# A change to a kernel

A Trainium2 kernel in Tile. Each change is traced through the code before it is run; then its result is given, and at the end why.

## The inputs

From the reference program:

~~~python
D_MODEL = 1024
BATCH = 1
SEQ = 512
DEPTH = 1
D_MIX = D_MODEL
HEAD_SIZE = 64
RWKV_DIM = D_MIX // 2
RWKV_HEADS = RWKV_DIM // HEAD_SIZE
POOL_DIM = D_MIX - RWKV_DIM
POOL_WINDOWS = (2, 4, 8, 16)
POOL_GROUPS = len(POOL_WINDOWS)
POOL_GROUP_DIM = POOL_DIM // POOL_GROUPS
DECAY_LORA = max(32, int(round(1.8 * D_MODEL ** 0.5 / 32)) * 32)
AAA_LORA = max(32, int(round(1.8 * D_MODEL ** 0.5 / 32)) * 32)
GATE_LORA = max(32, int(round(0.6 * D_MODEL ** 0.8 / 32)) * 32)
N_DIR = 2
RWKV_IN = 3 * RWKV_DIM + N_DIR * DECAY_LORA + N_DIR * AAA_LORA + GATE_LORA
D_IN = RWKV_IN + POOL_DIM
RWKV_SPLITS = (RWKV_DIM, 2 * RWKV_DIM, 3 * RWKV_DIM,
               3 * RWKV_DIM + N_DIR * DECAY_LORA,
               3 * RWKV_DIM + N_DIR * DECAY_LORA + N_DIR * AAA_LORA)
GN_EPS = 64e-5
RMS_EPS = 1e-5
N_KEYS = 128
N_EXPERTS = N_KEYS * N_KEYS
PEER_HEADS = 8
PEER_TOPK = 16
PEER_QDIM = 256
PEER_KHALF = PEER_QDIM // 2
PEER_BLOCK = 128
DEPTH_2 = 2
CHUNK = 64
def setup_inputs(seed=0):
    out = dict(first_inputs(seed))
    for name, value in second_inputs(seed + 1).items():
        if name != "x":
            out[name + "_2"] = value
    return out
def setup_inputs(seed=0):
    import zlib
    import numpy as np
    out = dict(_drawn_inputs(seed))
    spreads = {}
    factors = {'mem_norm_2': 8.0,
     'gla_gate_b_2': 3.506,
     'gla_out_norm_2': 13.565,
     'mem_qk_norm_2': 8.0,
     'conv_b_2': 2.848}
    for name, (base, spread) in spreads.items():
        noise = np.random.default_rng([zlib.crc32(name.encode()), seed]).standard_normal(out[name].shape)
        drawn = base * np.exp(spread * noise) if base else spread * noise
        out[name] = __import__('jax').numpy.asarray(drawn.astype(out[name].dtype))
    for name, factor in factors.items():
        out[name] = (out[name] * factor).astype(out[name].dtype)
    return out
~~~

## The kernel

This version passes the check below. Parts that the changes do not touch are left out, as marked.

~~~python
from contextlib import ExitStack
import math
import numpy as np
import concourse.bass as bass
import concourse.tile as tile
from concourse import mybir
F32 = mybir.dt.float32
F32R = mybir.dt.float32r
BF16 = mybir.dt.bfloat16
U32 = mybir.dt.uint32
AF = mybir.ActivationFunctionType
ALU = mybir.AluOpType
AX = mybir.AxisListType
PSUM = bass.MemoryType.PSUM
D = 1024
S = 512
NT = 4
KD = D // 128
# ... lines 19 to 22 left out
    return np.concatenate(out, axis=1)
# ... lines 24 to 29 left out
        self.parts, self.at, self.n = [], {}, 0
# ... lines 31 to 36 left out
        self.at[name] = self.n
        self.n += c
    def array(self):
        return np.concatenate(self.parts, axis=1)
def layout1(i):
# ... lines 42 to 75 left out
    lv = np.zeros((64, 2, 64), f)
# ... lines 77 to 91 left out
    at, n, parts = {}, 0, []
    for k, v in c.items():
        at[k] = (n, v.shape[1])
# ... lines 95 to 100 left out
def mm3(nc, out, l, r, start, stop):
    nc.tensor.matmul(out=out, lhsT=l[0], rhs=r[0], start=start, stop=False)
    nc.tensor.matmul(out=out, lhsT=l[0], rhs=r[1], start=False, stop=False)
    nc.tensor.matmul(out=out, lhsT=l[1], rhs=r[0], start=False, stop=stop)
# ... lines 105 to 108 left out
    V = nc.vector
# ... lines 110 to 112 left out
    V.reciprocal(out=r, in_=r)
    V.tensor_tensor(out=t, in0=m, in1=r, op=ALU.mult)
    V.scalar_tensor_tensor(out=t, in0=t, scalar=-0.5, in1=r, op0=ALU.mult, op1=ALU.mult)
    V.scalar_tensor_tensor(out=t, in0=t, scalar=1.5, in1=r, op0=ALU.add, op1=ALU.mult)
# ... lines 117 to 126 left out
def transpose_split(g, xn, hT, tb, ps, tag):
    nc = g.nc
    for h in range(2):
        pt = ps.tile([128, 4, 128], F32, tag=tag, name="ptr")
# ... lines 131 to 133 left out
def norm_hT(g, w_row, eps, hT, ps, tag, src=None, side="left", tiles=range(4)):
    nc, tc = g.nc, g.tc
    rt = dict(side=side, reuse_waits="tile")
    with tc.tile_pool(name="nrmw", bufs=1, **rt) as pw, tc.tile_pool(name="nrm", bufs=2, **rt) as p, \
            tc.tile_pool(name="nrms", bufs=4, **rt) as small:
        wbc = pw.tile([128, D], F32, name="wbc")
        nc.sync.dma_start(out=wbc, in_=w_row.partition_broadcast(128))
        for tb in tiles:
# ... lines 142 to 171 left out
def mixer(g, I):
    nc, tc = g.nc, g.tc
    V, A, G = nc.vector, nc.scalar, nc.gpsimd
    es = ExitStack()
    with es:
# ... lines 177 to 181 left out
        at, ca = g.at["pv1"], g.at["cst1"]
# ... lines 183 to 191 left out
        V.tensor_tensor(out=c0, in0=pvt[:, at["mu0"]:at["mu0"] + 16], in1=pvt[:, at["mu1"]:at["mu1"] + 16], op=ALU.add)
        V.tensor_scalar(out=c0, in0=c0, scalar1=-1.0, scalar2=1.0, op0=ALU.mult, op1=ALU.add)
        w.oka = kp.tile([128, 4], F32, name="oka")
        V.tensor_scalar(out=w.oka, in0=pvt[:, at["k_a"]:at["k_a"] + 4], scalar1=-1.0, scalar2=1.0, op0=ALU.mult, op1=ALU.add)
# ... lines 196 to 202 left out
        w.ps = es.enter_context(tc.tile_pool(name="w_ps", bufs=2, space=PSUM))
        w.pi = es.enter_context(tc.tile_pool(name="w_pi", bufs=2, space=PSUM))
        w.pr = es.enter_context(tc.tile_pool(name="w_pr", bufs=1, space=PSUM))
        mid = es.enter_context(ExitStack())
        with ExitStack() as tmp, tc.tile_pool(name="m_h", bufs=1, side="right") as hp, tc.tile_pool(name="m_w", bufs=WINB, side="right") as wp, \
                tc.tile_pool(name="m_ps", bufs=3, space=PSUM) as pm:
# ... lines 209 to 222 left out
            with tc.tile_pool(name="m_t", bufs=1, side="right") as tp:
# ... lines 224 to 230 left out
                for b in ORDER:
# ... lines 232 to 244 left out
                    if b < 16:
# ... lines 246 to 275 left out
                        if 10 <= b < 14:
# ... lines 277 to 280 left out
                            for d, src in ((0, dst), (1, vr)):
                                pt = w.pr.tile([128, 4, 128], F32, tag="r", name="ptr")
# ... lines 283 to 336 left out
        rt = dict(side="right", reuse_waits="tile")
# ... lines 338 to 345 left out
        w.pc = es.enter_context(tc.tile_pool(name="w_pc", bufs=1, space=PSUM, reuse_waits="tile"))
# ... lines 347 to 373 left out
        for tb in range(NT):
            acc[0, tb] = (w.ps, w.pi)[tb // 2].tile([128, S], F32, tag="pi"[tb // 2], name="acc")
        out_terms(0, early, True, False)
        for tb in range(3):
# ... lines 378 to 384 left out
        for tb in range(NT):
# ... lines 386 to 392 left out
        for tb in range(NT):
            nc.sync.dma_start(out=g.x[:, tb], in_=I["x"][tb * 128:(tb + 1) * 128, :])
            for half in range(2):
                xs = g.x[:, tb, half * 512:(half + 1) * 512]
# ... lines 397 to 409 left out
RAWB, WINB = 2, 3
def wkv_keys(g, w, h, kt, kk):
    nc = g.nc
    V, A = nc.vector, nc.scalar
# ... lines 414 to 416 left out
        V.tensor_scalar(out=kk[:, jj], in0=kt[:, jj], scalar1=w.col("k_k", j), scalar2=None, op0=ALU.mult)
        sq = w.e.tile([128, S], F32, tag="u2", name="sq")
        A.activation(out=sq, in_=kk[:, jj], func=AF.Square)
        p = w.ps.tile([128, S], F32, tag="p", name="p")
        nc.tensor.matmul(out=p, lhsT=w.bo, rhs=sq, start=True, stop=True)
        V.tensor_scalar(out=m[:, jj], in0=p, scalar1=1e-24, scalar2=None, op0=ALU.max)
# ... lines 423 to 425 left out
    V.tensor_tensor(out=kk, in0=kk, in1=r, op=ALU.mult)
    for jj in range(2):
        nc.sync.dma_start(out=g.rkk[2 * h + jj, :, 2], in_=kk[:, jj])
def wkv_set(g, w, j, pool, apool, bpool):
    P = Ctx()
# ... lines 431 to 437 left out
def wkv_load(g, w, j, pool, apool):
    P = wkv_set(g, w, j, pool, apool, w.b)
# ... lines 440 to 443 left out
def wkv_terms(g, w, j, spill=None):
    nc = g.nc
    V, A, G = nc.vector, nc.scalar, nc.gpsimd
    tp, ps, col = w.e, w.ps, w.col
    P = None if spill is not None else wkv_set(g, w, j, w.p, w.a, tp)
# ... lines 449 to 461 left out
    A.activation(out=y0, in_=sg, func=AF.Exp, scale=-CE)
    u = tp.tile([128, 2, S], F32, tag="u", name="u")
    A.activation(out=u, in_=y0, func=AF.Ln)
    W = tp.tile([128, 2, S], F32, tag="W", name="W")
    for d in range(2):
        V.scalar_tensor_tensor(out=u[:, d], in0=sg[:, d], scalar=CE, in1=u[:, d], op0=ALU.mult, op1=ALU.add)
        V.scalar_tensor_tensor(out=sg[:, d], in0=u[:, d], scalar=1.0, in1=y0[:, d], op0=ALU.subtract, op1=ALU.mult, reverse0=True)
        G.tensor_copy(out=w.w1[:, d, ::64], in_=sg[:, d, ::64])
        G.memset(sg[:, d, ::64], 0.0)
        V.tensor_tensor_scan(out=W[:, d], data0=sg[:, d], data1=w.w1[:, d], initial=0.0, op0=ALU.mult, op1=ALU.add)
    A.activation(out=u, in_=W, func=AF.Ln)
    A.activation(out=u, in_=u, func=AF.Exp, scale=-1.0)
    kd, bT = sg, a
    for d in range(2):
        A.activation(out=kd[:, d], in_=a[:, d], func=AF.Identity, scale=col("k_a", j), bias=w.oka[:, j:j + 1])
        G.tensor_tensor(out=kd[:, d], in0=k[d], in1=kd[:, d], op=ALU.mult)
        G.tensor_tensor(out=bT[:, d], in0=kk[d], in1=a[:, d], op=ALU.mult)
    for d in range(2):
        V.tensor_tensor(out=y0[:, d], in0=W[:, d], in1=u[:, d], op=ALU.mult)
        V.scalar_tensor_tensor(out=y0[:, d], in0=y0[:, d], scalar=2.0, in1=u[:, d], op0=ALU.subtract, op1=ALU.mult, reverse0=True)
    G.tensor_copy(out=w.WC[j], in_=W[:, :, 63::64])
# ... lines 483 to 486 left out
        V.scalar_tensor_tensor(out=AR[:, :, 1:64], in0=k3[:, :, 1:], scalar=-1.0, in1=W3[:, :, 0:63], op0=ALU.mult, op1=ALU.mult)
        V.tensor_scalar(out=AR[:, :, 0], in0=k3[:, :, 0], scalar1=-1.0, scalar2=None, op0=ALU.mult)
# ... lines 489 to 492 left out
        (G if d else V).tensor_tensor(out=AR[:, :, 64:128], in0=chunks(r[d]), in1=W3, op=ALU.mult)
# ... lines 494 to 497 left out
    G.tensor_tensor(out=s, in0=kd[:, 0], in1=kd[:, 1, ::-1], op=ALU.add)
    V.scalar_tensor_tensor(out=s, in0=r[0], scalar=col("r_k", j), in1=s, op0=ALU.mult, op1=ALU.mult)
    p = ps.tile([128, S], F32, tag="p", name="p")
    nc.tensor.matmul(out=p, lhsT=w.bo, rhs=s, start=True, stop=True)
    A.activation(out=s, in_=p, func=AF.Copy)
# ... lines 503 to 506 left out
    V, A = nc.vector, nc.scalar
# ... lines 508 to 521 left out
def wkv_inverse(g, w, P):
    nc = g.nc
    V, A, G = nc.vector, nc.scalar, nc.gpsimd
    ps, ip, mp = w.pi, w.i, w.m
# ... lines 526 to 533 left out
    X = ip.tile([128, 16, 16], F32, tag="X", name="X")
# ... lines 535 to 540 left out
        V.tensor_tensor(out=pr[:, 0:t, 0:t], in0=X[:, 0:t, t:t + 1].rearrange("p s o -> p o s").to_broadcast([128, t, t]),
                        in1=Tb[:, 0:t, 0:t].rearrange("p s c -> p c s"), op=ALU.mult)
        V.tensor_reduce(out=Tb[:, t, 0:t], in_=pr[:, 0:t, 0:t], axis=AX.X, op=ALU.add)
    Tt = ip.tile([128, 16, 16], F32, tag="Tt", name="Tt")
    G.tensor_copy(out=Tt, in_=Tb.rearrange("p s t -> p t s"))
# ... lines 546 to 558 left out
    for lv in range(2):
# ... lines 560 to 575 left out
def wkv_chain(g, w, P):
    nc = g.nc
    V, A, G = nc.vector, nc.scalar, nc.gpsimd
    pc, j = w.pc, P.j
    E = [slice(0, 64), slice(64, 128)]
    P.oT = w.g.tile([128, S], F32, tag="oT", name="oT", bufs=2)
    po = Z = None
# ... lines 583 to 586 left out
    for i in range(8):
        if i % 4 == 0:
            Z = w.z.tile([128, 4, 2, 2, 64], F32, tag="Z", name="Z")
# ... lines 590 to 597 left out
            po = pc.tile([128, 2, 4, 64], F32, tag="o", name="o")
# ... lines 599 to 608 left out
        for e, q in enumerate(E):
            for d in range(2):
                nc.tensor.matmul(out=po[q, d, i % 4], lhsT=z[q, e, d], rhs=P.AR[d][q, i, 64:128], start=(i % 4 == 0 and d == 0), stop=False)
# ... lines 612 to 630 left out
        for e, q in enumerate(E):
            for d in range(2):
                nc.tensor.matmul(out=po[q, d, i % 4], lhsT=z[:, e, d], rhs=P.sc[:, d, i, e, 64:128],
                                 start=False, stop=(i % 4 == 3 and d == 1))
        if i == 3:
            A.activation(out=P.oT[:, 0:256], in_=po[:, 0], func=AF.Copy)
            A.activation(out=P.oT[:, :255:-1].rearrange("p (c t) -> p c t", c=4), in_=po[:, 1], func=AF.Copy)
        elif i == 7:
            f = P.oT[:, 256:512].rearrange("p (c t) -> p c t", c=4)
            b = P.oT[:, 255::-1].rearrange("p (c t) -> p c t", c=4)
            V.tensor_tensor(out=f, in0=po[:, 0], in1=f, op=ALU.add)
            V.tensor_tensor(out=b, in0=po[:, 1], in1=b, op=ALU.add)
def wkv_out(g, w, P):
    nc = g.nc
    V, A, G = nc.vector, nc.scalar, nc.gpsimd
    ps, tp, j, o = w.pr, w.g, P.j, P.oT
# ... lines 647 to 652 left out
    G.tensor_tensor(out=bn, in0=bn, in1=vt, op=ALU.mult)
    p = ps.tile([128, S], F32, tag="r", name="p")
    nc.tensor.matmul(out=p, lhsT=w.bo, rhs=o, start=True, stop=True)
    V.scalar_tensor_tensor(out=o, in0=p, scalar=-1.0 / 64, in1=o, op0=ALU.mult, op1=ALU.add)
    m = tp.tile([128, S], F32, tag="m", name="m")
    A.activation(out=m, in_=o, func=AF.Square)
    p = ps.tile([128, S], F32, tag="r", name="p")
    nc.tensor.matmul(out=p, lhsT=w.bo, rhs=m, start=True, stop=True)
    V.tensor_scalar(out=m, in0=p, scalar1=1.0 / 64, scalar2=64e-5, op0=ALU.mult, op1=ALU.add)
# ... lines 662 to 664 left out
    V.tensor_tensor(out=r, in0=o, in1=r, op=ALU.mult)
    A.activation(out=r, in_=r, func=AF.Identity, scale=w.col("lnw", j), bias=w.col("lnb", j))
    V.tensor_tensor(out=r, in0=r, in1=bn, op=ALU.add)
    V.tensor_tensor(out=r, in0=r, in1=gt, op=ALU.mult)
# ... lines 669 to 679 left out
def layout2(i):
# ... lines 681 to 694 left out
    at, n, parts = {}, 0, []
    for k, v in c.items():
        at[k] = (n, v.shape[1])
        n += v.shape[1]
        parts.append(v)
    o["cst2"] = np.concatenate(parts, axis=1)
    return o, {"cst2": at}
def topk16(V, vals, idx, src, tmp):
    V.max(out=vals[:, 0:8], in_=src)
    V.max_index(out=idx[:, 0:8], in_max=vals[:, 0:8], in_values=src)
    V.match_replace(out=tmp, in_to_replace=vals[:, 0:8], in_values=src, imm_value=-3.0e38)
    V.max(out=vals[:, 8:16], in_=tmp)
    V.max_index(out=idx[:, 8:16], in_max=vals[:, 8:16], in_values=tmp)
def peer(g, I):
    nc, tc = g.nc, g.tc
    V, A, G = nc.vector, nc.scalar, nc.gpsimd
    es = ExitStack()
    with es:
        hp = es.enter_context(tc.tile_pool(name="p_h", bufs=1))
# ... lines 714 to 725 left out
        G.iota(iota, pattern=[[1, 128]], base=0, channel_multiplier=0, allow_small_or_imprecise_dtypes=True)
        with tc.tile_pool(name="p_q", bufs=1) as qp:
            vals = qp.tile([128, NT, 16, 16], F32, name="vals")
            idx = qp.tile([128, NT, 16, 16], U32, name="idx")
            with tc.tile_pool(name="p_n", bufs=2) as np_, tc.tile_pool(name="p_n1", bufs=1) as n1, \
                    tc.tile_pool(name="p_ns", bufs=4) as small, \
                    tc.tile_pool(name="p_w", bufs=3) as wp, tc.tile_pool(name="p_ps", bufs=2, space=PSUM) as ps:
                wbc = n1.tile([128, D], F32, name="wbc")
                nc.sync.dma_start(out=wbc, in_=I["nw"][1:2, :].partition_broadcast(128))
                keys = n1.tile([128, 16, 128], F32, name="keys")
                nc.sync.dma_start(out=keys, in_=I["keys_l"].rearrange("p (a b) -> p a b", a=16))
                for tb in range(NT):
                    xn = h3 if tb == 3 else np_.tile([128, D], F32, tag="xn", name="xn")
                    norm_rows(g, g.x[:, tb], wbc, 1e-5, xn, small)
                    transpose_split(g, xn, hT, tb, ps, "tr")
                for b in range(16):
                    hi, lo = load_split(g, wp, I["wq_l"][:, b * 1024:(b + 1) * 1024], [128, 1024], "wq", G)
                    p = ps.tile([128, S], F32, tag="mm", name="pmm")
                    for k in range(KD):
                        mm3(nc, p, (hi[:, k * 128:(k + 1) * 128], lo[:, k * 128:(k + 1) * 128]), (hT[0][:, k], hT[1][:, k]),
# ... lines 746 to 748 left out
                    p = ps.tile([128, NT, 128], F32, tag="sc", name="psc")
                    for tb in range(NT):
                        nc.tensor.matmul(out=p[:, tb], lhsT=q[:, tb * 128:(tb + 1) * 128], rhs=keys[:, b], start=True, stop=True)
                    s = np_.tile([128, NT, 128], F32, tag="s", name="s")
                    A.activation(out=s, in_=p, func=AF.Copy)
                    for tb in range(NT):
                        tmp = np_.tile([128, 128], F32, tag="tmp", name="tmp")
                        topk16(V, vals[:, tb, b], idx[:, tb, b], s[:, tb], tmp)
            gp = es.enter_context(tc.tile_pool(name="p_g", bufs=EARLY, side="right"))
            gls = {}
            def first(j):
                hi, lo = load_split(g, up, I["u_l"][j], [128, 1024], "u", G if j < EARLY else V)
                p = sp_.tile([128, TD], F32, tag="S", name="S")
                for k in range(KD):
                    mm3(nc, p, (hi[:, k * 128:(k + 1) * 128], lo[:, k * 128:(k + 1) * 128]), (hT[0][:, k, 0:TD], hT[1][:, k, 0:TD]),
# ... lines 764 to 779 left out
            with tc.tile_pool(name="p_t", bufs=2) as tp, tc.tile_pool(name="p_t1", bufs=1) as t1, \
                    tc.tile_pool(name="p_tp", bufs=2, space=PSUM) as ps, tc.tile_pool(name="p_ta", bufs=1, space=PSUM) as pa:
# ... lines 782 to 790 left out
                for tb in range(NT):
# ... lines 792 to 807 left out
                    V.tensor_tensor(out=ga, in0=sc, in1=sc[:, :, 0:1].to_broadcast([128, 8, 16]), op=ALU.subtract)
                    A.activation(out=ga, in_=ga, func=AF.Exp)
                    sm = tp.tile([128, 8], F32, tag="sm", name="sm")
                    V.tensor_reduce(out=sm, in_=ga, axis=AX.X, op=ALU.add)
                    V.reciprocal(out=sm, in_=sm)
                    V.tensor_tensor(out=ga, in0=ga, in1=sm[:, :, None].to_broadcast([128, 8, 16]), op=ALU.mult)
# ... lines 814 to 818 left out
                    p = ps.tile([128, 4, 128], F32, tag="pb", name="t4")
# ... lines 820 to 822 left out
                    ts = slice(tb * 128, (tb + 1) * 128)
# ... lines 824 to 838 left out
                V.tensor_tensor(out=ab[:, 1], in0=posT, in1=pro, op=ALU.subtract)
                for s_, (src, dst) in enumerate(((i1T, i1s), (i2T, i2s))):
                    acc = pa.tile([128, S], F32, tag=f"acc{s_}", name=f"acc{s_}")
                    mks = []
                    for q in range(18):
                        if q < 16:
                            pb = ps.tile([128, S], F32, tag="pb", name="pb")
# ... lines 846 to 855 left out
                p = ps.tile([128, 4, 128], F32, tag="pb", name="t4")
                nc.tensor.transpose(out=p[:, 0], in_=cf, identity=g.ident)
                V.tensor_copy(out=code3, in_=p[:, 0])
        with tc.tile_pool(name="p_r", bufs=3) as rp, tc.tile_pool(name="p_st", bufs=2) as stp, \
                tc.tile_pool(name="p_rp", bufs=3, space=PSUM) as ps:
            for c in range(TD // WCH):
                st = stp.tile([128, 128, WCH], F32, tag="st", name="st")
                for t0 in range(0, WCH, 4):
                    L = rp.tile([128, 4, 128], F32, tag="L", name="L")
                    R = rp.tile([128, 4, 128], F32, tag="R", name="R")
                    p = ps.tile([128, 4, 128], F32, tag="w", name="w")
# ... lines 867 to 885 left out
        one = es.enter_context(tc.tile_pool(name="p_one", bufs=1))
# ... lines 887 to 891 left out
        def gather(n):
            s = n % 128
            r = rows.tile([128, D], F32, tag="r", name="r")
            G.indirect_dma_start(out=r, out_offset=None, in_=I["u_r" if n < 128 else "v_r"],
                                 in_offset=bass.IndirectOffsetOnAxis(ap=code3[:, s:s + 1], axis=0))
            if n < 128:
                V.scalar_tensor_tensor(out=junk, in0=r, scalar=1.0, in1=h3, op0=ALU.mult, op1=ALU.mult,
                                       accum_out=dots[:, s:s + 1])
# ... lines 900 to 912 left out
        with tc.manual_schedule(engines={mybir.EngineType.Pool}):
            for j in range(128):
                gs = list(range(gathered(j), gathered(j + 1)))
                for n in gs[:1]:
# ... lines 917 to 924 left out
                G.tensor_tensor(out=vl[:, 0:at_], in0=vraw[:, 0:at_], in1=vh[:, 0:at_].bitcast(F32), op=ALU.subtract)
                if at_ < 1024:
                    V.tensor_tensor(out=vl[:, at_:], in0=vraw[:, at_:], in1=vh[:, at_:].bitcast(F32), op=ALU.subtract)
                for n in gs[1:]:
# ... lines 929 to 940 left out
                if 128 - LAST <= j < 127:
                    continue
                for tb in range(NTD):
                    ts = slice(tb * 128, (tb + 1) * 128)
                    for q, (ah, al, vh, vl) in enumerate(held):
                        for h in range(2):
                            hs = slice(h * 512, (h + 1) * 512)
                            mm3(nc, acc[tb][h], (ah[:, ts], al[:, ts]), (vh[:, hs], vl[:, hs]), j == 0,
# ... lines 949 to 953 left out
        with tc.tile_pool(name="p_fs", bufs=4) as small:
            wbc = rows.tile([128, D], F32, tag="r", name="wbc")
            nc.sync.dma_start(out=wbc, in_=I["nw"][2:3, :].partition_broadcast(128))
            for tb in (3, 0, 1, 2):
                src = out3
                if tb < 3:
                    src = rows.tile([128, D], F32, tag="r", name="src")
                    for h in range(2):
                        hs = slice(h * 512, (h + 1) * 512)
                        V.tensor_tensor(out=src[:, hs], in0=acc[tb][h], in1=g.x[:, tb, hs], op=ALU.add)
                norm_rows(g, src, wbc, 1e-5, g.x[:, tb], small)
NFF = 22
# ... lines 966 to 968 left out
def _rows(w, blocks):
    return np.concatenate([_cols(np.concatenate([w[:, a:a + m] for a, m in bl], axis=1), [(0, sum(m for _, m in bl))])
                           for bl in blocks], axis=1)
def layout3(i):
    f = np.float32
    o, at = {}, {}
# ... lines 975 to 978 left out
    o["lamv"] = i["diff_lambda_2"][0].reshape(1, 256)
# ... lines 980 to 988 left out
    for q in range(2):
        pk.add(f"dqk{q}", np.tile(i["diff_qk_norm_2"][0, q], 2))
        for l in range(2):
            pk.add(f"mqk{l}{q}", np.tile(i["mem_qk_norm_2"][l, q], 2))
    pk.add("don", i["diff_out_norm_2"][0])
# ... lines 994 to 1009 left out
    return o, at
def setup3(g, I):
    nc = g.nc
    nv = I["pv3"].shape[1]
# ... lines 1014 to 1019 stand in the diff
    nc.gpsimd.tensor_scalar(out=rs, in0=rs, scalar1=1.0 / w, scalar2=eps, op0=ALU.mult, op1=ALU.add)
    nc.gpsimd.tensor_tensor(out=rs, in0=rs, in1=g.negh[:, 0:1].to_broadcast([128, n]), op=ALU.pow)
def load_w(g, wp, src, n, pool):
    nc = g.nc
    raw = wp.tile([128, n], F32, tag="raw", name="raw", bufs=3)
    nc.sync.dma_start(out=raw, in_=src)
    hi = wp.tile([128, n], F32R, tag="wh", name="wh")
    lo = wp.tile([128, n], F32R, tag="wl", name="wl")
    split(nc, hi, lo, raw, nc.gpsimd if pool else None)
    return hi, lo
def project(g, wT, hT, width, wp, ps, evac, tiles=range(4)):
    nc = g.nc
    ws = [load_w(g, wp, wT[:, k * width:(k + 1) * width], width, k % 2) for k in range(KD)]
    for tb in tiles:
        p = ps.tile([128, width], F32, tag="pj", name="pj")
        t = slice(tb * 128, (tb + 1) * 128)
        for k in range(KD):
            mm3(nc, p, (hT[0][:, k, t], hT[1][:, k, t]), ws[k], k == 0, k == KD - 1)
        evac(tb, p)
# ... lines 1039 to 1045 stand in the diff
    for mt in range(2):
        xt = p.tile([128, D], F32, tag="xin", name="xin", bufs=1)
        nc.sync.dma_start(out=xt, in_=I["mem"][mt * 128:(mt + 1) * 128, :])
        xn = p.tile([128, D], F32, tag="xn", name="xn", bufs=1)
        norm_rows(g, xt, wbc, EPS2, xn, small)
        transpose_split(g, xn, mT, mt, pool["pw"], "pw")
    q = [pool[n].tile([128, 512], F32, tag=n, name=f"pkv{mt}") for mt, n in enumerate(("po", "oT"))]
    for k in range(KD):
        w = load_split(g, p, I[f"w_kv{l}"][k * 128:(k + 1) * 128, :], [128, 512], "wk", G if k % 2 else None)
        for mt in range(2):
            t = slice(mt * 128, (mt + 1) * 128)
            mm3(nc, q[mt], (mT[0][:, k, t], mT[1][:, k, t]), w, k == 0, k == KD - 1)
    for mt in range(2):
        t = slice(mt * 128, (mt + 1) * 128)
        A.activation(out=vm[:, mt], in_=q[mt][:, 256:512], func=AF.Copy)
        sq = p.tile([128, 256], F32, tag="sqm", name="sqm")
        A.activation(out=sq, in_=q[mt][:, 0:256], func=AF.Square)
        rs = small.tile([128, 4], F32, tag="rs4", name="rs4")
        head_rstd(g, small, rs, heads(sq), 4, 64, EPS2)
        V.tensor_tensor(out=heads(sq), in0=heads(q[mt][:, 0:256]), in1=rs[:, :, None].to_broadcast([128, 4, 64]), op=ALU.mult)
# ... lines 1066 to 1074 stand in the diff
    nc = g.nc
    V, A, G = nc.vector, nc.scalar, nc.gpsimd
    sq = tp.tile([128, 256], F32, tag="msq", name="msq")
    A.activation(out=sq, in_=v, func=AF.Square)
    rs = small.tile([128, 4], F32, tag="rs4", name="rs4")
    head_rstd(g, small, rs, heads(sq), 4, 64, EPS2)
    V.tensor_tensor(out=heads(sq), in0=heads(v), in1=rs[:, :, None].to_broadcast([128, 4, 64]), op=ALU.mult)
    pt = ps.tile([128, 2, 128], F32, tag="pt", name="pt")
    for j in range(2):
        nc.tensor.transpose(out=pt[:, j], in_=sq[:, j * 128:(j + 1) * 128], identity=g.ident)
    A.activation(out=mqT[:, :, tb * 128:(tb + 1) * 128], in_=pt, func=AF.Copy, scale=gs)
def cross(g, l, qT, kz, vm, yT, tp, small, pool):
    nc = g.nc
    V, A, G = nc.vector, nc.scalar, nc.gpsimd
    for j in range(2):
        PT = [tp.tile([128, 2, S], F32, tag="big", name="PT") for e in range(2)]
# ... lines 1091 to 1097 stand in the diff
            pe = tp.tile([128, 2, 256], F32, tag="mid", name="pe")
            sm = small.tile([128, 2], F32, tag="sm2", name="sm2")
            for e in range(2):
                A.activation(out=pe[:, e], in_=p[:, e], func=AF.Exp, bias=mx[:, e:e + 1], accum_out=sm[:, e:e + 1])
            V.reciprocal(out=sm, in_=sm)
            for e in range(2):
                V.tensor_scalar(out=pe[:, e], in0=pe[:, e], scalar1=sm[:, e:e + 1], scalar2=None, op0=ALU.mult)
            pt = pool["pw"].tile([128, 2, 2, 128], F32, tag="pw", name="ptt")
            for e in range(2):
                for mt in range(2):
                    nc.tensor.transpose(out=pt[:, e, mt], in_=pe[:, e, mt * 128:(mt + 1) * 128], identity=g.ident)
            for e in range(2):
                A.activation(out=PT[e][:, :, t], in_=pt[:, e], func=AF.Copy)
        po = pool["oT"].tile([128, S], F32, tag="oT", name="pom")
        for e in range(2):
            for mt in range(2):
# ... lines 1114 to 1136 stand in the diff
    g.tiles = range(4) if l else (3, 0, 1, 2)
# ... lines 1138 to 1152 stand in the diff
            with tc.tile_pool(name="l_m", bufs=2, reuse_waits="tile") as p:
                memory_kv(g, I, l, kz, vm, p, small, pool)
            yp = pool_("l_y", 1)
            last = (3, 4, 5) if l else (4, 5)
            return {k: tuple(hT[q][:, k] for q in range(2)) if k in last else
                    tuple(yp.tile([128, S], F32R, name=f"y{k}{q}") for q in range(2)) for k in range(8)}
        (gla if l else diff)(g, I, l, es, hT, mem, kz, vm, mqT, gs, wp, tp, small, pool)
    conv_ffn(g, I, l)
# ... lines 1161 to 1189 stand in the diff
                qk = tp.tile([128, 256], F32, tag="qk", name="qk")
                A.activation(out=qk, in_=p[:, 0:256], func=AF.Copy)
                A.activation(out=vN[:, tb, h], in_=p[:, 256:384], func=AF.Copy)
                sq = tp.tile([128, 256], F32, tag="sq", name="sq")
                A.activation(out=sq, in_=qk, func=AF.Square)
                rs = small.tile([128, 4], F32, tag="rsq", name="rsq")
                head_rstd(g, small, rs, heads(sq), 4, 64, EPS2)
                V.tensor_tensor(out=heads(sq), in0=heads(qk), in1=rs[:, :, None].to_broadcast([128, 4, 64]), op=ALU.mult)
# ... lines 1198 to 1207 stand in the diff
            oT = pool["oT"].tile([128, S], F32, tag="oT", name="oT")
            for tb in range(NT):
                t = slice(tb * 128, (tb + 1) * 128)
                n = (tb + 1) * 128
                ex = tp.tile([128, 2, 512], F32, tag="big", name="ex")
# ... lines 1213 to 1227 stand in the diff
                p = pool["pw"].tile([128, 4, 128], F32, tag="pw", name="pw")
                for u in range(tb + 1):
                    nc.tensor.transpose(out=p[:, u], in_=w[:, u * 128:(u + 1) * 128], identity=g.ident)
                wT = tp.tile([128, 4, 128], F32, tag="wT", name="wT")
                A.activation(out=wT[:, 0:tb + 1], in_=p[:, 0:tb + 1], func=AF.Copy)
                po = pool["po"].tile([128, 128], F32, tag="po", name="po")
                for u in range(tb + 1):
                    nc.tensor.matmul(out=po, lhsT=wT[:, u], rhs=vN[:, u, h], start=(u == 0), stop=(u == tb))
                o = tp.tile([128, 128], F32, tag="o", name="o")
                s1 = small.tile([128, 1], F32, tag="s1", name="s1")
                A.activation(out=o, in_=po, func=AF.Square, accum_out=s1)
                G.tensor_scalar(out=s1, in0=s1, scalar1=1.0 / 128, scalar2=EPS2, op0=ALU.mult, op1=ALU.add)
                G.tensor_tensor(out=s1, in0=s1, in1=g.negh[:, 0:1], op=ALU.pow)
# ... lines 1241 to 1247 stand in the diff
            A.activation(out=v, in_=p, func=AF.Copy)
            mem_queries(g, l, tb, v, mqT, tp, small, pool["pt"], gs)
        project(g, I["w_d_l"][:, 0:KD * 256], hT, 256, wp, pool["pj"], mq, g.tiles)
        proj(0)
        yT = mem()
# ... lines 1253 to 1258 left out
        for h in range(6):
            bs = tp.tile([128, 640], F32, tag="bs", name="bs", bufs=1)
            lh = tab[:, h:h + 1].to_broadcast([32, 128])
            for a, n in ((0, 512), (512, 128)):
                p = pool["lg"].tile([128, 512], F32, tag="lg", name="pb")
# ... lines 1264 to 1269 left out
        cross(g, l, mqT, kz, vm, yT, tp, small, pool)
# ... lines 1271 to 1274 left out
        out_part(g, yT, I[f"w_out{l}"], [0, 1, 2, 3, 6, 7], wp, pool["pj"])
        out_part(g, yT, I[f"w_out{l}"], [4, 5], wp, pool["pj"])
def gla(g, I, l, es, hT, mem, kz, vm, mqT, gs_, wp, tp, small, pool):
    nc, tc = g.nc, g.tc
    V, A, G = nc.vector, nc.scalar, nc.gpsimd
    if True:
# ... lines 1281 to 1289 left out
        nc.sync.dma_start(out=gon, in_=I["gon"].partition_broadcast(128).rearrange("p o d -> p (o d)"))
        glT = ap.tile([16, S], F32, name="glT")
        gs = ap.tile([128, NT, 4, 192], F32, name="gs")
        def mq(tb, p):
            v = tp.tile([128, 272], F32, tag="mv", name="mv")
            A.activation(out=v, in_=p, func=AF.Copy)
            pt = pool["pt"].tile([16, 128], F32, tag="pt", name="ptg")
            nc.tensor.transpose(out=pt, in_=v[:, 0:16], identity=g.ident)
            A.activation(out=glT[:, tb * 128:(tb + 1) * 128], in_=pt, func=AF.Copy)
            mem_queries(g, l, tb, v[:, 16:272], mqT, tp, small, pool["pt"], gs_)
        def gates():
            es_ = []
            for h in range(4):
                px = pool["lg"].tile([96, S], F32, tag="lg", name="px")
# ... lines 1304 to 1306 left out
                A.activation(out=cs[h], in_=px, func=AF.Identity, bias=g.c3(f"gb{h}")[0:96])
                A.activation(out=e, in_=cs[h], func=AF.Abs)
            for e in es_:
                A.activation(out=e, in_=e, func=AF.Exp, scale=-1.0)
            for e in es_:
                A.activation(out=e, in_=e, func=AF.Ln, bias=1.0)
            for h in range(4):
                e, x = es_[h], cs[h]
                V.scalar_tensor_tensor(out=e, in0=x, scalar=0.0, in1=e, op0=ALU.min, op1=ALU.subtract)
                V.tensor_tensor_scan(out=x, data0=rs_[0:96], data1=e, initial=0.0, op0=ALU.mult, op1=ALU.add)
            for h in range(4):
                A.activation(out=dec[h], in_=chunks(cs[h])[:, :, 63:64].rearrange("p c o -> p (c o)"), func=AF.Exp, scale=1.0 / 16)
        def rproj(q):
            def evac(tb, p):
                o = gs[:, tb, 2 * q:2 * q + 2]
# ... lines 1322 to 1324 left out
            project(g, I["w_g_l"][:, o:o + KD * 384], hT, 384, wp, pool["pj"], evac, g.tiles)
        def proj(h):
            def evac(tb, p):
# ... lines 1328 to 1330 left out
                pt = pool["pt"].tile([96, 2, 128], F32, tag="pt", name="ptq")
                for q in range(2):
                    nc.tensor.transpose(out=pt[:, q], in_=t[:, 96 * q:96 * q + 96], identity=g.ident)
                for q in range(2):
                    A.activation(out=qk[h % 2][q][:, tb * 128:(tb + 1) * 128], in_=pt[:, q], func=AF.Copy, scale=(1.0 if q else 96 ** -0.5))
            o = KD * (272 + 768 + 384 * h)
            project(g, I["w_g_l"][:, o:o + KD * 384], hT, 384, wp, pool["pj"], evac, g.tiles)
        def attend(h):
# ... lines 1339 to 1344 left out
            A.activation(out=qe, in_=cs[h], func=AF.Exp, scale=1.0 / 16)
            A.activation(out=ki, in_=cs[h], func=AF.Exp, scale=-1.0 / 16)
            c3 = chunks(cs[h])
            V.tensor_tensor(out=chunks(kt), in0=c3[:, :, 63:64].to_broadcast([96, 8, 64]), in1=c3, op=ALU.subtract)
            A.activation(out=kt, in_=kt, func=AF.Exp, scale=1.0 / 16)
# ... lines 1350 to 1355 left out
            pf = pool["lg"].tile([128, 4, 128], F32, tag="lg", name="pf")
            for tb in range(NT):
                t = slice(tb * 128, (tb + 1) * 128)
                nc.tensor.matmul(out=pf[:, tb], lhsT=ke[:, t], rhs=qi[:, t], start=True, stop=True)
            for e_ in range(2):
                r = slice(64 * e_, 64 * e_ + 64)
                A.activation(out=sc[r, :, r], in_=pf[r, :, r], func=AF.Copy)
            pp = pool["lg"].tile([128, 4, 128], F32, tag="lg", name="pp")
            for tb in range(NT):
                t = slice(tb * 128, (tb + 1) * 128)
                nc.tensor.matmul(out=pp[:, tb], lhsT=ki[:, t], rhs=qe[:, t], start=True, stop=True)
            V.copy_predicated(out=sc, mask=pm, data=pp)
            kn = tp.tile([128, NT, 96], F32, tag="kn", name="kn")
            p = pool["pw"].tile([128, NT, 96], F32, tag="pw", name="pk")
            for tb in range(NT):
# ... lines 1371 to 1373 left out
            for tb in range(NT):
                v = vN[:, tb, h]
                po = pool["po"].tile([128, 192], F32, tag="po", name="po")
                for e_ in range(2):
                    r = slice(64 * e_, 64 * e_ + 64)
                    c = 2 * tb + e_
                    nc.tensor.matmul(out=po[r], lhsT=qe[:, c * 64:(c + 1) * 64], rhs=st, start=True, stop=False)
# ... lines 1381 to 1386 left out
                nc.tensor.matmul(out=po, lhsT=sc[:, tb], rhs=v, start=False, stop=True)
                s1 = small.tile([128, 1], F32, tag="s1", name="s1")
                jk = tp.tile([128, 192], F32, tag="jk", name="jk", bufs=1)
                A.activation(out=jk, in_=po, func=AF.Square, accum_out=s1)
                G.tensor_scalar(out=s1, in0=s1, scalar1=1.0 / 192, scalar2=EPS2, op0=ALU.mult, op1=ALU.add)
                G.tensor_tensor(out=s1, in0=s1, in1=g.negh[:, 0:1], op=ALU.pow)
                V.scalar_tensor_tensor(out=gs[:, tb, h], in0=po, scalar=s1, in1=gs[:, tb, h], op0=ALU.mult, op1=ALU.mult)
        def outT(j):
            for u in range(3):
                p = pool["oT"].tile([128, S], F32, tag="oT", name="oT")
                for tb in range(NT):
                    fl = gs[:, tb].rearrange("p h d -> p (h d)")
                    c = (3 * j + u) * 128
                    nc.tensor.transpose(out=p[:, tb * 128:(tb + 1) * 128], in_=fl[:, c:c + 128], identity=g.ident)
                split(nc, yT[3 * j + u][0], yT[3 * j + u][1], p)
        project(g, I["w_g_l"][:, 0:KD * 272], hT, 272, wp, pool["pj"], mq, g.tiles)
        rproj(0)
        rproj(1)
        yT = mem()
        ap = es.enter_context(tc.tile_pool(name="g_b", bufs=1, reuse_waits="tile"))
        vN = ap.tile([128, NT, 4, 192], F32, name="vN")
# ... lines 1408 to 1418 left out
        cross(g, l, mqT, kz, vm, yT, tp, small, pool)
# ... lines 1420 to 1427 left out
        out_part(g, yT, I[f"w_out{l}"], [6, 7, 0, 1, 2], wp, pool["pj"])
        out_part(g, yT, I[f"w_out{l}"], [3, 4, 5], wp, pool["pj"])
def conv_ffn(g, I, l):
    nc, tc = g.nc, g.tc
    V, A, G = nc.vector, nc.scalar, nc.gpsimd
    rt = dict(reuse_waits="tile")
    with ExitStack() as es:
        yp = es.enter_context(tc.tile_pool(name="f_y", bufs=1, **rt))
        yT = (yp.tile([128, NFF, S], F32R, name="fTh"), yp.tile([128, NFF, S], F32R, name="fTl"))
        hT = g.hT
        with tc.tile_pool(name="f_w", bufs=3, side="right", **rt) as wp, tc.tile_pool(name="f_t", bufs=2, side="right", **rt) as tp, \
                tc.tile_pool(name="f_tr", bufs=2, space=PSUM, **rt) as pt, tc.tile_pool(name="f_ps", bufs=4, space=PSUM, **rt) as ps:
            norm_hT(g, I["nw2"][3 * l + 1:3 * l + 2, :], EPS2, hT, pt, "tr")
            dp = es.enter_context(tc.tile_pool(name="f_d", bufs=DN_LAST, **rt))
            for b in range(NFF):
                ws, ups = [], []
                for q in range(2):
                    o = (2 * b + q) * 1024
                    ws.append(load_split(g, wp, I[f"w_up{l}"][:, o:o + 1024], [128, 1024], "wu", G if q else None))
                    ups.append(ps.tile([128, S], F32, tag="up", name="pu"))
                for t in (slice(0, 384), slice(384, 512)) if b == 0 else (slice(0, 512),):
                    for (hi, lo), p in zip(ws, ups):
                        for k in range(KD):
                            mm3(nc, p[:, t], (hi[:, k * 128:(k + 1) * 128], lo[:, k * 128:(k + 1) * 128]), (hT[0][:, k, t], hT[1][:, k, t]),
                                k == 0, k == KD - 1)
                cc = []
                for q, p in enumerate(ups):
                    c = tp.tile([128, S], F32, tag=f"c{q}", name=f"c{q}")
                    ch = q * NFF + b
                    A.activation(out=c, in_=p, func=AF.Identity, scale=g.c3(f"cw{l}2", ch), bias=g.c3(f"cb{l}", ch))
                    V.scalar_tensor_tensor(out=c[:, 1:], in0=p[:, :S - 1], scalar=g.c3(f"cw{l}1", ch), in1=c[:, 1:], op0=ALU.mult, op1=ALU.add)
                    V.scalar_tensor_tensor(out=c[:, 2:], in0=p[:, :S - 2], scalar=g.c3(f"cw{l}0", ch), in1=c[:, 2:], op0=ALU.mult, op1=ALU.add)
# ... lines 1460 to 1462 left out
                split(nc, yT[0][:, b], yT[1][:, b], cc[0])
        with tc.tile_pool(name="f_pd", bufs=1, space=PSUM, **rt) as ps:
            acc = [[ps.tile([128, 512], F32, name=f"dn{half}{tb}") for tb in range(NT)] for half in (1, 0)][::-1]
            for half in range(2):
                hs = slice(half * 512, (half + 1) * 512)
                ks = list(range(NFF))
                groups = [[k] for k in ks[:NFF - DN_LAST * half]] + ([ks[NFF - DN_LAST:]] if half else [])
                for gr in groups:
                    ws = {}
                    for k in gr:
                        raw = dp.tile([128, 512], F32, tag="raw", name="raw", bufs=2)
                        nc.sync.dma_start(out=raw, in_=I[f"w_dn{l}"][k * 128:(k + 1) * 128, hs])
                        ws[k] = tuple(dp.tile([128, 512], F32R, tag=f"wd{q}", name=f"wd{q}") for q in range(2))
                        split(nc, *ws[k], raw, G if k % 2 else None)
                    for tb in range(NT):
                        t = slice(tb * 128, (tb + 1) * 128)
                        for k in gr:
                            mm3(nc, acc[half][tb], (yT[0][:, k, t], yT[1][:, k, t]), ws[k], k == 0, k == NFF - 1)
                for tb in range(NT):
                    xs = g.x[:, tb, hs]
                    V.tensor_tensor(out=xs, in0=acc[half][tb], in1=xs, op=ALU.add)
# ... lines 1484 to 1486 left out
    arrays, at = {}, {}
# ... lines 1488 to 1492 left out
def build(nc, tc, I, out, at):
    g = Ctx()
    g.nc, g.tc, g.at = nc, tc, at
    with ExitStack() as es:
        g.es = es
        g.cpool = es.enter_context(tc.tile_pool(name="const", bufs=1))
        dp = es.enter_context(tc.tile_pool(name="dram", bufs=1, space=bass.MemoryType.DRAM))
# ... lines 1500 to 1508 left out
        for tb in range(NT):
# ... lines 1510 to 1513 left out
    arrays, at = layout(inputs)
# ... lines 1515 to 1521 left out
~~~

## The check

Each version is built for the chip and then run in the instruction-level simulator with its race detector on. The run must end, and the outputs must be finite and agree with the reference within bounds. A version can fail by a data race, a semaphore race, a deadlock, NaN or inf, wrong values, a read of memory that it has not written, or a refusal by the build. The simulator fills memory that was never written with NaN and refuses most reads of bytes that still belong to an earlier tile. Tile gives a tile its slot at its first write; tiles of one tag take their slots in the order in which the code first writes them, while other ready work may be reordered; a deadlock over slots is found when the kernel is built.

## Change 1, to the kernel above

~~~diff
--- before.py
+++ after.py
@@ -1014,6 +1014,26 @@
     g.pv3 = g.cpool.tile([128, nv], F32, name="pv3t")
     nc.sync.dma_start(out=g.pv3, in_=I["pv3"])
     g.c3 = lambda name, j=0: g.pv3[:, g.at["pv3"][name] + j:g.at["pv3"][name] + j + 1]
+    V, A = nc.vector, nc.scalar
+    lam_init = 0.8 - 0.6 * math.exp(-0.3 * 0)
+    g.nlam = g.cpool.tile([128, 1], F32, name="nlam")
+    with g.tc.tile_pool(name="lam", bufs=1) as tp:
+        lv = tp.tile([128, 4, 64], F32, name="lv")
+        nc.sync.dma_start(out=lv, in_=I["lamv"].partition_broadcast(128).rearrange("p o (a b) -> p (o a) b", a=4))
+        lp = tp.tile([128, 2, 64], F32, name="lp")
+        V.tensor_tensor(out=lp, in0=lv[:, 0:4:2], in1=lv[:, 1:4:2], op=ALU.mult)
+        le = tp.tile([128, 2], F32, name="le")
+        V.tensor_reduce(out=le, in_=lp, axis=AX.X, op=ALU.add)
+        A.activation(out=le, in_=le, func=AF.Exp)
+        V.tensor_tensor(out=g.nlam, in0=le[:, 1:2], in1=le[:, 0:1], op=ALU.subtract)
+        V.tensor_scalar(out=g.nlam, in0=g.nlam, scalar1=-lam_init, scalar2=None, op0=ALU.add)
+    g.don = g.cpool.tile([128, 1], F32, name="don")
+    V.tensor_scalar(out=g.don, in0=g.c3("don"), scalar1=1.0 - lam_init, scalar2=None, op0=ALU.mult)
+    g.dq = g.cpool.tile([128, 1], F32, name="dq")
+    V.tensor_scalar(out=g.dq, in0=g.c3("dqk0"), scalar1=0.125, scalar2=None, op0=ALU.mult)
+    g.mqg = [g.cpool.tile([128, 1], F32, name=f"mqg{l}") for l in range(2)]
+    for l in range(2):
+        V.tensor_scalar(out=g.mqg[l], in0=g.c3(f"mqk{l}0"), scalar1=0.125, scalar2=None, op0=ALU.mult)
 def head_rstd(g, small, rs, sq, n, w, eps):
     nc = g.nc
     nc.vector.tensor_reduce(out=rs, in_=sq, axis=AX.X, op=ALU.add)
@@ -1039,7 +1059,6 @@
 def memory_kv(g, I, l, kz, vm, p, small, pool):
     nc, tc = g.nc, g.tc
     V, A, G = nc.vector, nc.scalar, nc.gpsimd
-    G.memset(kz, 0.0)
     mT = tuple(p.tile([128, KD, 256], F32R, name=f"mT{q}", bufs=1) for q in range(2))
     wbc = p.tile([128, D], F32, name="mwbc", bufs=1)
     nc.sync.dma_start(out=wbc, in_=I["nw2"][3 * l + 2:3 * l + 3, :].partition_broadcast(128))
@@ -1066,9 +1085,7 @@
         pt = pool["pw"].tile([128, 2, 128], F32, tag="pw", name="pt")
         for j in range(2):
             nc.tensor.transpose(out=pt[:, j], in_=sq[:, j * 128:(j + 1) * 128], identity=g.ident)
-        for e in range(2):
-            r = slice(64 * e, 64 * e + 64)
-            A.activation(out=kz[r, :, e, t], in_=pt[r], func=AF.Copy, scale=g.c3(f"mqk{l}1")[r])
+        A.activation(out=kz[:, :, t], in_=pt, func=AF.Copy, scale=g.c3(f"mqk{l}1"))
 def heads(ap, d=64):
     return ap.rearrange("p (h d) -> p h d", d=d)
 def mem_queries(g, l, tb, v, mqT, tp, small, ps, gs):
@@ -1091,7 +1108,9 @@
         for tb in range(NT):
             t = slice(tb * 128, (tb + 1) * 128)
             p = pool["lg"].tile([128, 2, 256], F32, tag="lg", name="lgm")
-            nc.tensor.matmul(out=p, lhsT=qT[:, j, t], rhs=kz[:, j], start=True, stop=True)
+            for e in range(2):
+                r = slice(64 * e, 64 * e + 64)
+                nc.tensor.matmul(out=p[:, e], lhsT=qT[r, j, t], rhs=kz[r, j], start=True, stop=True)
             mx = small.tile([128, 2], F32, tag="mx2", name="mx2")
             V.tensor_reduce(out=mx, in_=p, axis=AX.X, op=ALU.max)
             V.tensor_scalar(out=mx, in0=mx, scalar1=-1.0, scalar2=None, op0=ALU.mult)
@@ -1114,23 +1133,29 @@
                 nc.tensor.matmul(out=po[64 * e:64 * e + 64], lhsT=vm[:, mt, (2 * j + e) * 64:(2 * j + e + 1) * 64],
                                  rhs=PT[e][:, mt], start=(mt == 0), stop=(mt == 1))
         split(nc, yT[6 + j][0], yT[6 + j][1], po)
+OUT_COLS = (slice(0, 384), slice(384, 768), slice(768, 1024))
 def out_part(g, yT, w, ks, wp, ps):
     nc = g.nc
+    few = 3 * len(ks) <= LW
     ws = {}
-    both = 2 * len(ks) <= 8
-    for half in range(2):
+    def part(tb, c):
+        t = slice(tb * 128, (tb + 1) * 128)
+        p = ps.tile([128, 384], F32, tag="pj", name="po")[:, 0:c.stop - c.start]
         for k in ks:
-            ws[k, half] = load_w(g, wp, w[k * 128:(k + 1) * 128, half * 512:(half + 1) * 512], 512, k % 2)
-        if both and half == 0:
-            continue
+            mm3(nc, p, (yT[k][0][:, t], yT[k][1][:, t]), ws[k, c.start], k == ks[0], k == ks[-1])
+        xs = g.x[:, tb, c]
+        nc.vector.tensor_tensor(out=xs, in0=p, in1=xs, op=ALU.add)
+    for c in OUT_COLS:
+        for k in ks:
+            ws[k, c.start] = load_w(g, wp, w[k * 128:(k + 1) * 128, c], c.stop - c.start, k % 2)
+        if not few:
+            for tb in range(NT):
+                part(tb, c)
+    if few:
         for tb in range(NT):
-            t = slice(tb * 128, (tb + 1) * 128)
-            for hf in range(2) if both else (half,):
-                p = ps.tile([128, 512], F32, tag="pj", name="po")
-                for k in ks:
-                    mm3(nc, p, (yT[k][0][:, t], yT[k][1][:, t]), ws[k, hf], k == ks[0], k == ks[-1])
-                xs = g.x[:, tb, hf * 512:(hf + 1) * 512]
-                nc.vector.tensor_tensor(out=xs, in0=p, in1=xs, op=ALU.add)
+            for c in OUT_COLS:
+                part(tb, c)
+LW = 9
 def layer(g, I, l):
     nc, tc = g.nc, g.tc
     V, A, G = nc.vector, nc.scalar, nc.gpsimd
@@ -1138,15 +1163,14 @@
     with ExitStack() as es:
         pool_ = lambda n, b, **k: es.enter_context(tc.tile_pool(name=n, bufs=b, reuse_waits="tile", **k))
         hT = g.hT
-        wp = pool_("l_w", 8, side="right")
+        wp = pool_("l_w", LW, side="right")
         pool = {n: pool_("l_p" + n, b, space=PSUM) for n, b in (("lg", 2), ("pw", 1), ("po", 1), ("oT", 1), ("pt", 1), ("pj", 2))}
         norm_hT(g, I["nw2"][3 * l:3 * l + 1, :], EPS2, hT, pool["lg"], "lg", side="right", tiles=g.tiles)
         yp = pool_("l_k", 1)
-        kz = yp.tile([128, 2, 2, 256], F32, name="kz")
+        kz = yp.tile([128, 2, 256], F32, name="kz")
         vm = yp.tile([128, 2, 256], F32, name="vm")
         mqT = yp.tile([128, 2, S], F32, name="mqT")
-        gs = yp.tile([128, 1], F32, name="gs")
-        V.tensor_scalar(out=gs, in0=g.c3(f"mqk{l}0"), scalar1=0.125, scalar2=None, op0=ALU.mult)
+        gs = g.mqg[l]
         tp = pool_("l_t", 2)
         small = pool_("l_s", 6)
         def mem():
@@ -1161,29 +1185,11 @@
 def diff(g, I, l, es, hT, mem, kz, vm, mqT, gs, wp, tp, small, pool):
     nc, tc = g.nc, g.tc
     V, A, G = nc.vector, nc.scalar, nc.gpsimd
-    lam_init = 0.8 - 0.6 * math.exp(-0.3 * l)
     if True:
         ap = es.enter_context(tc.tile_pool(name="d_a", bufs=1, reuse_waits="tile"))
-        lv = ap.tile([128, 4, 64], F32, name="lv")
-        nc.sync.dma_start(out=lv, in_=I["lamv"].partition_broadcast(128).rearrange("p o (a b) -> p (o a) b", a=4))
-        lp = ap.tile([128, 2, 64], F32, name="lp")
-        V.tensor_tensor(out=lp, in0=lv[:, 0:4:2], in1=lv[:, 1:4:2], op=ALU.mult)
-        le = ap.tile([128, 2], F32, name="le")
-        V.tensor_reduce(out=le, in_=lp, axis=AX.X, op=ALU.add)
-        A.activation(out=le, in_=le, func=AF.Exp)
-        nlam = ap.tile([128, 1], F32, name="nlam")
-        V.tensor_tensor(out=nlam, in0=le[:, 1:2], in1=le[:, 0:1], op=ALU.subtract)
-        V.tensor_scalar(out=nlam, in0=nlam, scalar1=-lam_init, scalar2=None, op0=ALU.add)
-        don = ap.tile([128, 1], F32, name="don")
-        V.tensor_scalar(out=don, in0=g.c3("don"), scalar1=1.0 - lam_init, scalar2=None, op0=ALU.mult)
-        dq = ap.tile([128, 1], F32, name="dq")
-        V.tensor_scalar(out=dq, in0=g.c3("dqk0"), scalar1=0.125, scalar2=None, op0=ALU.mult)
         vN = ap.tile([128, NT, 6, 128], F32, name="vN")
         qT = [ap.tile([128, S], F32, name=f"qT{i}") for i in range(2)]
-        kT = [ap.tile([128, 2, S], F32, name=f"kT{i}") for i in range(2)]
-        for i in range(2):
-            G.memset(kT[i][0:64, 1], 0.0)
-            G.memset(kT[i][64:128, 0], 0.0)
+        kT = [ap.tile([128, S], F32, name=f"kT{i}") for i in range(2)]
         def proj(h):
             def evac(tb, p):
                 t = slice(tb * 128, (tb + 1) * 128)
@@ -1198,10 +1204,8 @@
                 pt = pool["pt"].tile([128, 2, 128], F32, tag="pt", name="ptq")
                 for q in range(2):
                     nc.tensor.transpose(out=pt[:, q], in_=sq[:, q * 128:(q + 1) * 128], identity=g.ident)
-                A.activation(out=qT[h % 2][:, t], in_=pt[:, 0], func=AF.Copy, scale=dq)
-                for m in range(2):
-                    r = slice(64 * m, 64 * m + 64)
-                    A.activation(out=kT[h % 2][r, m, t], in_=pt[r, 1], func=AF.Copy, scale=g.c3("dqk1")[r])
+                A.activation(out=qT[h % 2][:, t], in_=pt[:, 0], func=AF.Copy, scale=g.dq)
+                A.activation(out=kT[h % 2][:, t], in_=pt[:, 1], func=AF.Copy, scale=g.c3("dqk1"))
             o = KD * (256 + 384 * h)
             project(g, I["w_d_l"][:, o:o + KD * 384], hT, 384, wp, pool["pj"], evac, g.tiles)
         def attend(h):
@@ -1213,15 +1217,16 @@
                 mx = small.tile([128, 2], F32, tag="mx", name="mx")
                 sm = small.tile([128, 2], F32, tag="sm", name="sm")
                 for m in range(2):
+                    r = slice(64 * m, 64 * m + 64)
                     p = pool["lg"].tile([128, 512], F32, tag="lg", name="lg")
-                    nc.tensor.matmul(out=p[:, 0:n], lhsT=qT[h % 2][:, t], rhs=kT[h % 2][:, m, 0:n], start=True, stop=True)
+                    nc.tensor.matmul(out=p[:, 0:n], lhsT=qT[h % 2][r, t], rhs=kT[h % 2][r, 0:n], start=True, stop=True)
                     V.tensor_tensor_reduce(out=ex[:, m, 0:n], in0=p[:, 0:n], in1=T[:, h, 512 - n:512], scale=1.0, scalar=-3.0e38,
                                            op0=ALU.add, op1=ALU.max, accum_out=mx[:, m:m + 1])
                 V.tensor_scalar(out=mx, in0=mx, scalar1=-1.0, scalar2=None, op0=ALU.mult)
                 for m in range(2):
                     A.activation(out=ex[:, m, 0:n], in_=ex[:, m, 0:n], func=AF.Exp, bias=mx[:, m:m + 1], accum_out=sm[:, m:m + 1])
                 V.reciprocal(out=sm, in_=sm)
-                V.tensor_tensor(out=sm[:, 1:2], in0=sm[:, 1:2], in1=nlam, op=ALU.mult)
+                V.tensor_tensor(out=sm[:, 1:2], in0=sm[:, 1:2], in1=g.nlam, op=ALU.mult)
                 w = tp.tile([128, 512], F32, tag="mid", name="w")
                 V.tensor_scalar(out=w[:, 0:n], in0=ex[:, 0, 0:n], scalar1=sm[:, 0:1], scalar2=None, op0=ALU.mult)
                 V.scalar_tensor_tensor(out=w[:, 0:n], in0=ex[:, 1, 0:n], scalar=sm[:, 1:2], in1=w[:, 0:n], op0=ALU.mult, op1=ALU.add)
@@ -1241,7 +1246,7 @@
                 V.tensor_scalar(out=o, in0=po, scalar1=s1, scalar2=None, op0=ALU.mult)
                 nc.tensor.transpose(out=oT[:, t], in_=o, identity=g.ident)
             of = tp.tile([128, S], F32, tag="of", name="of", bufs=1)
-            A.activation(out=of, in_=oT, func=AF.Copy, scale=don)
+            A.activation(out=of, in_=oT, func=AF.Copy, scale=g.don)
             split(nc, yT[h][0], yT[h][1], of, G)
         def mq(tb, p):
             v = tp.tile([128, 256], F32, tag="mv", name="mv")
~~~

### Trace

1. The hunks in order.
- `setup3`: new `g.nlam`, `g.don`, `g.dq`, `g.mqg[0..1]`, each [128,1] in `g.cpool`; scratch `lv`, `lp`, `le` in pool `lam`.
- `memory_kv`: the memset of `kz` goes; `kz` is now [128,2,256], filled by one copy per `mt`.
- `cross`: one matmul with K=128, N=512 becomes two with K=64, N=256, both into the `lg` tile `p`.
- `out_part`: three column slices of 384, 384, 256; `pj` tile [128,384]; `LW` = 9.
- `layer`: pool `l_w` goes from 8 to 9 slots, `kz` halves, `gs` becomes `g.mqg[l]`.
- `diff`: the local constants go; `kT` is [128,S] without zero halves; the logits use 64-partition operands.

2. Constants. Is each written before it is read? `g.pv3` is loaded first, then `V.tensor_scalar(out=g.don, in0=g.c3("don") ...)` and its neighbours write all 128 partitions. `le` is reduced, exponentiated, then subtracted into `g.nlam`, and each step depends on the last through a tile, so Tile supplies the waits. `lam_init` uses `-0.3 * 0`. `(gla if l else diff)` runs `diff` only for l = 0, so the old value was the same 0.8 - 0.6 = 0.2. The call of `setup3` is on a line left out. The names `mqg0`, `mqg1` are distinct, so one slot each.

3. `kz`. `A.activation(out=kz[:, :, t], in_=pt ...)` has output [128,2,128] and input [128,2,128]; mt = 0 writes columns 0..127 and mt = 1 writes 128..255. Both j and all 128 partitions are covered, so the removed memset leaves no unwritten byte. Previously the half r of `kz[r, :, e]` held head e and the other half was zero, so contracting over r alone gives the same sum.

4. `kT`. `A.activation(out=kT[h % 2][:, t], in_=pt[:, 1] ...)` writes all partitions for each of the four tb. The reads `kT[h % 2][r, 0:n]` span n = 128, 256, 384 and finally 512 columns, all written by `proj(h)`. `qT[h % 2][r, t]` and `kT[..][r, 0:n]` start on the same partition, 0 or 64, a legal row-tile position.

5. The row tiles in `diff`. For m = 0 the contraction is on partitions 0..63, for m = 1 on 64..127. Do they meet in PSUM? `p = pool["lg"].tile([128, 512] ...)` sits inside the loop over m, and `lg` has two slots of one bank. So while both tiles are live, m = 0 is in one bank and m = 1 in the other; either bank is taken again only after its `tensor_tensor_reduce` has read it. These two matmuls never share a bank unordered.

6. The row tiles in `cross`. Here `p = pool["lg"].tile([128, 2, 256] ...)` is allocated once per tb, before the loop over e. Its size is 2·256·4 = 2048 bytes per partition, exactly one bank. For j = 0, tb = 0:
- e = 0: r = 0..63, lhsT `qT[0:64, 0, 0:128]`, row tile starting at 0, output `p[:, 0]`, 128 partitions, columns 0..255.
- e = 1: r = 64..127, lhsT `qT[64:128, 0, 0:128]`, row tile starting at 64, output `p[:, 1]`, 128 partitions, columns 256..511.
Both write all four quadrants of one bank. At a middle trip (j = 0, tb = 2) and the last (j = 1, tb = 3) the pair is the same, only the slot alternates.

7. Does anything hold e = 1 back until e = 0 is finished? Both are on TensorE, with disjoint bytes, no data dependence and no instruction between them that waits for the first. The Trainium skill's page "PSUM — Partial Sum Buffer" says that different row tiles cannot access one PSUM bank at the same time, that software must order them, and that two such writes into one bank × quadrant raise the collision, or give silently wrong sums at one or two columns. Here the width is 256 columns. The skill's page "TensorE: Matmul & The Clock Gate" says that matmuls in different row groups run concurrently, about 4 ns apart at the start, so queue order does not separate these writes. Tile orders two TensorE instructions only by queue order, which its rules except for row tiles. No line closes this suspicion.

8. Do older matmuls show the same pairing? In `wkv_chain`, `out=po[q, d, i % 4], lhsT=z[q, e, d]` uses row tile q with output partitions q: the two halves write different quadrants. The old `cross` matmul used all 128 rows. So among the printed lines the pairing of different rows and equal quadrants in one bank is new.

9. Would `start=True` on e = 1 damage e = 0? It clears written-bits for the bank, not data, and neither group accumulates further. On values alone the pair would be sound.

10. `out_part`. For `[4, 5]`, 3·2 = 6 tiles; for `[3, 4, 5]`, 9 tiles, equal to the 9 slots of `wh` and `wl`. All nine are written before the parts that read them, and they displace only weights whose readers come earlier in the code, so no cycle arises. For 6 or 5 rows, `few` is false, and at most 6 are live per slice; the next slice waits for matmuls already emitted. `project` needs 8 at once, below 9. The parts for c = 0..384, 384..768, 768..1024 cover 1024 columns once. `[128, 384]` fp32 is 1536 bytes, within a bank, and successive `pj` groups take full-row matmuls.

11. Space. The widest `wh`/`wl` tile falls from 512 to 384 columns: 2·9·1536 = 27,648 bytes against 2·8·2048 = 32,768. `kz` and `kT` shrink too. The total does not grow materially.

12. Weighing. Values, slots and initialisation close. What remains is step 6: two TensorE writes from row tiles 0 and 64 into one bank and all its quadrants, back to back and unordered, on every trip of `cross`. The forecast is a PSUM bank conflict reported as a race; the doubt is whether the detector covers two writes of one engine.

Verdict before the run: it fails with a data race (chance of passing: 33 in 100).

### Result

The version failed with a data race.

~~~text
PsumBankConflict: PSUM bank conflict (core 0): PE WRITE(lgm_18585) and the earlier PE WRITE(lgm_18585) both use PSUM bank 0, partitions 0-31, and nothing orders them: the earlier instruction is PE instruction #9200 and engine PE is only synchronized with PE instructions through #9188. PSUM collision: two Tensor Engine matmuls from different row tiles (stationary operands at SBUF partitions 0 and 64, tiling mode 64x128) write the same PSUM bank quadrant (partitions 0-127 and 0-127) without ordering. The PE array runs different row tiles of one tiling mode concurrently; on trn2 this is NRT error 1004 (PSUM_COLLISION) at 4 or more fp32 columns per matmul and silently wrong sums at 1-2 columns.
Prior Instruction I-18586 :  PE Matmult wait:S[Activation_49]>=1182 out=[dt.float32@lgm_18585_set:[[512, 128], [1, 256]]] in=[dt.float32@kz_17694_set:[[512, 64], [1, 256]], dt.float32@mqT_17696_set:[[1024, 64], [1, 128]]] start_tensor_calc=True stop_tensor_calc=True tile_size=(64, 128) tile_position=(0, 0) 
Current Instruction I-18587 :  PE Matmult out=[dt.float32@lgm_18585_set+256:[[512, 128], [1, 256]]] in=[dt.float32@kz_17694_set+32768:[[512, 64], [1, 256]], dt.float32@mqT_17696_set+65536:[[1024, 64], [1, 128]]] start_tensor_calc=True stop_tensor_calc=True tile_size=(64, 128) tile_position=(64, 0)  update:S[PE_49]+=7
~~~

## Trying a fix

Steps 6 and 7 found this fault: `lgm_18585` is the one-bank `p`, and I-18586 and I-18587 write it from row tiles 0 and 64 with PE synchronized only through #9188. Each row tile needs its own bank, as `lg` already gives in `diff`.

~~~diff
--- before.py
+++ after.py
@@ -1108,15 +1108,15 @@
         for tb in range(NT):
             t = slice(tb * 128, (tb + 1) * 128)
-            p = pool["lg"].tile([128, 2, 256], F32, tag="lg", name="lgm")
+            p = [pool["lg"].tile([128, 256], F32, tag="lg", name=f"lgm{e}") for e in range(2)]
+            mx = small.tile([128, 2], F32, tag="mx2", name="mx2")
             for e in range(2):
                 r = slice(64 * e, 64 * e + 64)
-                nc.tensor.matmul(out=p[:, e], lhsT=qT[r, j, t], rhs=kz[r, j], start=True, stop=True)
-            mx = small.tile([128, 2], F32, tag="mx2", name="mx2")
-            V.tensor_reduce(out=mx, in_=p, axis=AX.X, op=ALU.max)
+                nc.tensor.matmul(out=p[e], lhsT=qT[r, j, t], rhs=kz[r, j], start=True, stop=True)
+                V.tensor_reduce(out=mx[:, e:e + 1], in_=p[e], axis=AX.X, op=ALU.max)
             V.tensor_scalar(out=mx, in0=mx, scalar1=-1.0, scalar2=None, op0=ALU.mult)
             pe = tp.tile([128, 2, 256], F32, tag="mid", name="pe")
             sm = small.tile([128, 2], F32, tag="sm2", name="sm2")
             for e in range(2):
-                A.activation(out=pe[:, e], in_=p[:, e], func=AF.Exp, bias=mx[:, e:e + 1], accum_out=sm[:, e:e + 1])
+                A.activation(out=pe[:, e], in_=p[e], func=AF.Exp, bias=mx[:, e:e + 1], accum_out=sm[:, e:e + 1])
             V.reciprocal(out=sm, in_=sm)
             for e in range(2):
~~~

The two matmuls now write two live tiles, so two banks; a bank returns to `lg` only after its reduce and its `Exp` have read it, and those waited for the matmul. The new load is both `lg` slots per trip, with no third `lg` tile asked for before both are read, so no slot cycle arises. PSUM stays at eight banks. A later fault hidden by this stop, likely in left-out lines, is the remaining doubt. Chance of passing: 89 in 100.

The patched version passed the check.

The run confirms the patch; the patched version was not run on a chip. The fault is cured: each row tile writes its own bank, and the split into 64-partition operands stays. No order beyond what slot reuse needs is added. What is given up is an overlap: one trip now holds both `lg` slots, so the next trip's first matmul waits for an `Exp` of this one. No other printed place needs the same mend.

## Why change 1 failed

The deciding rule is in the Trainium skill's page "PSUM — Partial Sum Buffer": different row tiles of one tiling mode may not write one bank × quadrant unordered. Queue order alone does not order them, and Tile adds nothing to it. Formerly a single matmul over all 128 rows, with zeros in the other half of `kz`, left no second row tile. A chip would be harmed: 256 columns exceeds the 4 at which the page reports error 1004.

The trace in hindsight. The forecast was right, and by the real cause. Steps 6 and 7 decided it, and both hold.

The recounts agree: 2·9·1536 = 27,648 against 2·8·2048 = 32,768, nine tiles for `[3, 4, 5]` against `LW` = 9, and 0.8 - 0.6 = 0.2.

The doubt in step 12, whether the detector covers two writes of one engine, is settled: it does. Step 5 cleared the pair in `diff`; the patched version keeps those lines and passes. Step 2 left the call of `setup3` open; the same version ends with correct outputs. No second fault showed.

To carry over. When matmuls of one tiling mode contract over different row tiles, as the halves of a split contraction do, check that no two of them write the same PSUM bank and quadrant unless something beyond queue order orders them; disjoint columns of one bank are not enough.
